# A change to a kernel

A Trainium2 kernel in Tile. Each change is traced through the code before it is run; then its result is given, and at the end why.

## The inputs

From the reference program:

~~~python
D_MODEL = 1024
BATCH = 1
SEQ = 1024
DEPTH = 2
CHUNK = 64
N_A_LAYERS = DEPTH // 2
N_B_LAYERS = DEPTH - N_A_LAYERS
GMLP_BLOCK = 128
GMLP_WIDTH = D_MODEL
GMLP_GROUPS = 8
GMLP_GROUP_DIM = GMLP_WIDTH // GMLP_GROUPS
N_HEADS = 16
HEAD_DIM = D_MODEL // N_HEADS
LEFT_CHUNKS = 8
BAND = (LEFT_CHUNKS + 1) * CHUNK
PAD = LEFT_CHUNKS * CHUNK
REL_CLIP = 128
REL_SIZE = 2 * REL_CLIP + 1
D_FF = ((8 * D_MODEL // 3 + 127) // 128) * 128
CONV_WIDTH = 3
EPS = 1e-6
NEG_INF = -1e30
kernel_name = "hybrid_gmlp_chunkattn_yoco_convffn"
_drawn_inputs = setup_inputs
def setup_inputs(seed: int = 0) -> dict:
    key = jax.random.key(seed)
    ks = jax.random.split(key, 20)
    nrm = lambda k, shape, s: jax.random.normal(k, shape, jnp.float32) * s
    gain = lambda k, shape: 1.0 + nrm(k, shape, 0.02)
    HD = N_HEADS * HEAD_DIM
    return {
        "x": nrm(ks[0], (BATCH, SEQ, D_MODEL), 1.0),
        "a_norm_g": gain(ks[1], (N_A_LAYERS, D_MODEL)),
        "a_w_in": nrm(ks[2], (N_A_LAYERS, D_MODEL, 2 * GMLP_WIDTH), D_MODEL ** -0.5),
        "a_v_norm_g": gain(ks[3], (N_A_LAYERS, GMLP_WIDTH)),
        "a_w_s": nrm(ks[4], (N_A_LAYERS, GMLP_GROUPS, GMLP_BLOCK, GMLP_BLOCK), GMLP_BLOCK ** -0.5),
        "a_b_s": 1.0 + nrm(ks[5], (N_A_LAYERS, GMLP_GROUPS, GMLP_BLOCK), 0.01),
        "a_w_out": nrm(ks[6], (N_A_LAYERS, GMLP_WIDTH, D_MODEL), GMLP_WIDTH ** -0.5),
        "kv_norm_g": gain(ks[7], (D_MODEL,)),
        "w_kv": nrm(ks[8], (D_MODEL, 2 * HD), D_MODEL ** -0.5),
        "b_norm_g": gain(ks[9], (N_B_LAYERS, D_MODEL)),
        "b_w_q": nrm(ks[10], (N_B_LAYERS, D_MODEL, HD), D_MODEL ** -0.5),
        "b_rel_bias": nrm(ks[11], (N_B_LAYERS, N_HEADS, REL_SIZE), 0.5),
        "b_w_o": nrm(ks[12], (N_B_LAYERS, HD, D_MODEL), HD ** -0.5),
        "f_norm_g": gain(ks[13], (DEPTH, D_MODEL)),
        "f_w_in": nrm(ks[14], (DEPTH, D_MODEL, 2 * D_FF), D_MODEL ** -0.5),
        "f_conv_w": nrm(ks[15], (DEPTH, CONV_WIDTH, 2 * D_FF), CONV_WIDTH ** -0.5),
        "f_conv_b": nrm(ks[16], (DEPTH, 2 * D_FF), 0.01),
        "f_w_down": nrm(ks[17], (DEPTH, D_FF, D_MODEL), D_FF ** -0.5),
        "final_norm_g": gain(ks[18], (D_MODEL,)),
    }
def setup_inputs(seed=0):
    import zlib
    import numpy as np
    out = dict(_drawn_inputs(seed))
    spreads = {}
    factors = {'a_norm_g': 2.825,
     'a_v_norm_g': 6.2,
     'a_b_s': 8.0,
     'kv_norm_g': 8.0,
     'b_norm_g': 8.0,
     'f_norm_g': 3.267,
     'f_conv_b': 6.822,
     'final_norm_g': 8.412,
     'b_rel_bias': 3.492}
    for name, (base, spread) in spreads.items():
        noise = np.random.default_rng([zlib.crc32(name.encode()), seed]).standard_normal(out[name].shape)
        drawn = base * np.exp(spread * noise) if base else spread * noise
        out[name] = __import__('jax').numpy.asarray(drawn.astype(out[name].dtype))
    for name, factor in factors.items():
        out[name] = (out[name] * factor).astype(out[name].dtype)
    return out
~~~

## The kernel

This version passes the check below. Parts that the changes do not touch are left out, as marked.

~~~python
from contextlib import ExitStack
from itertools import chain, cycle
import numpy as np
import concourse.bass as bass
import concourse.tile as tile
from concourse import mybir
from concourse._compat import with_exitstack
F32 = mybir.dt.float32
F32R = mybir.dt.float32r
AF = mybir.ActivationFunctionType
ALU = mybir.AluOpType
AX = mybir.AxisListType
PSUM = bass.MemoryType.PSUM
DRAM = bass.MemoryType.DRAM
P = 128
T = 1024
D = 1024
H = 512
KD = D // P
NB = T // P
FF = 2816
# ... lines 22 to 28 stand in the diff
C_AG, C_VG, C_KVG, C_BG, C_FG = 0, 8, 16, 24, 32
C_CW = 48
C_CB = C_CW + 2 * 3 * 2 * NF
C_B256 = C_CB + 2 * 2 * NF
C_N = C_B256 + NH
def f32(ap):
    return ap.bitcast(F32)
@with_exitstack
def trunk(ctx: ExitStack, tc: tile.TileContext, x, a_win, a_wv, a_wst, a_bs, a_wout, w_kv, w_q, w_o,
          f_win, f_wdown, bias, cst, consts, fgain, out):
    nc = tc.nc
    V, S, G = nc.vector, nc.scalar, nc.gpsimd
    ctx.enter_context(tc.manual_schedule(engines={mybir.EngineType.PE}))
    clock, pending, inside = [0.0], [], [False]
    behind = {}
    def tick(n=H):
        clock[0] += max(n / 2400, 0.107) + 0.0025
        if inside[0]:
            return
        inside[0] = True
        while pending and pending[0][0] <= clock[0]:
            pending.pop(0)[2]()
        inside[0] = False
    def put_off(us, fn):
        pending.append((clock[0] + us, len(pending), fn))
        pending.sort(key=lambda e: e[0])
    def catch_up():
        while pending:
            pending.pop(0)[2]()
    cp = ctx.enter_context(tc.tile_pool(name="cp", bufs=1))
    yp = ctx.enter_context(tc.tile_pool(name="yp", bufs=16))
    wp = ctx.enter_context(tc.tile_pool(name="wp", bufs=4))
    dp = ctx.enter_context(tc.tile_pool(name="dp", bufs=1, space=DRAM))
    psum = {}
    def open_psum(n, bufs, small=4):
        psum["ctx"], psum["n"] = ExitStack(), n
        psum["a"] = psum["ctx"].enter_context(tc.tile_pool(name="pj", bufs=bufs, space=PSUM, reuse_waits="tile"))
        open_small(small)
    def open_small(bufs=4):
        psum["s"] = psum["ctx"].enter_context(tc.tile_pool(name="sm", bufs=bufs, space=PSUM, reuse_waits="tile"))
    raws = {}
    def open_raw(bufs):
        raws["ctx"] = ExitStack()
        raws["p"] = raws["ctx"].enter_context(tc.tile_pool(name="wr", bufs=bufs, reuse_waits="tile"))
    def new_raw(shape, name="raw"):
        return raws["p"].tile(shape, F32, tag="raw", name=name)
    def open_places():
        psum["ctx"], psum["turn"] = ExitStack(), ExitStack()
        psum["up"], psum["gate"] = [None] * 2, [None] * 2
        for i, ctx, side in ((0, "ctx", "right"), (1, "turn", "left")):
            pool = psum[ctx].enter_context(tc.tile_pool(name=f"pl{i}", bufs=1, space=PSUM, side=side, reuse_waits="tile"))
# ... lines 80 to 86 left out
    def psS(name):
        if "banks" in psum:
            return next(psum["banks"])
        return psum["s"].tile([P, H], F32, tag="ps", name=name)
    cc = cp.tile([P, C_N], F32, name="cc")
    ident = cp.tile([P, P], F32, name="ident")
# ... lines 93 to 95 left out
    nc.scalar.dma_start(cc, cst)
    G.memset(ones, 1.0)
    ones_r = cp.tile([P, P], F32R, name="ones_r")
    S.copy(ones_r, ones)
    G.memset(mhalf, -0.5)
    def col(c):
        return cc[:, c:c + 1]
    def split(hi, lo, src, eng=V):
        behind[S] = S.copy(hi, src)
        return eng.tensor_tensor(lo, src, f32(hi), op=ALU.subtract)
    class Halves:
        def __init__(self, tiles):
            self.tiles = [t.rearrange("p (k c) -> p k c", c=P) for t in tiles]
        def __getitem__(self, i):
# ... lines 110 to 123 stand in the diff
        for i in range(2):
            split(*ws[i], raw.rearrange("p k c -> p (k c)")[:, halves[i]], lo if lo and i else V)
        return tuple(Halves(t) for t in zip(*ws))
    def proj(ps, w, xs):
        for _ in products(ps, w, xs, range(KD), KD - 1):
            pass
    def products(ps, w, xs, ks, last, first=0):
        wh, wl = w
        n = ps.shape[1]
        for k in ks:
            while xs[k] is None:
                pending.pop(0)[2]()
            nc.tensor.matmul(ps, wh[:, k, :], xs[k][0], start=k == first, stop=False)
            tick(n)
            yield
            nc.tensor.matmul(ps, wl[:, k, :], xs[k][0], start=False, stop=False)
            tick(n)
            yield
        for k in ks:
            nc.tensor.matmul(ps, wh[:, k, :], xs[k][1], start=False, stop=k == last)
            tick(n)
            yield
    halves = [slice(0, H), slice(H, T)]
    def rstd_of(sums, n, pool):
        v = pool.tile([P, NB], F32, tag="st", name="st")
        r = pool.tile([P, NB], F32, tag="st", name="st")
        behind["mean"] = V.tensor_scalar(v[:, :n], sums, 1.0 / D, EPS, op0=ALU.mult, op1=ALU.add)
        behind[G] = G.tensor_tensor(r[:, :n], v[:, :n], mhalf[:, :n], op=ALU.pow)
# ... lines 152 to 160 left out
        rr = pool.tile([P, NB], F32R, tag="st", name="rr")
# ... lines 162 to 170 left out
    def square_sum(acc, h, m, pool, cs=slice(0, H), apart=False, eng=(2,)):
        if m < 2:
            acc.append(pool.tile([P, H], F32, tag="acc", name="acc", bufs=accs[0]))
# ... lines 174 to 182 left out
        (G if m in eng else V).tensor_tensor(a, a, sq, op=ALU.add)
        if m == KD - 2 and not (apart and cs.start):
            V.tensor_tensor(a, a, acc[1][:, cs], op=ALU.add)
    def rstd_rows(acc, pool, then, cs=slice(0, H)):
# ... lines 187 to 195 left out
    def new_y():
        return yp.tile([P, H], F32R, tag="yh", name="yh"), yp.tile([P, H], F32R, tag="yl", name="yl")
    class Row:
        def __init__(self, parts):
            self.parts = parts
# ... lines 201 to 206 left out
    def norm(h, acc, t, X):
        def scale(r):
            bc = spread(r, npl, S)
            def tile_k(k):
                y = h[k][:, halves[t]]
                V.tensor_tensor(y, y, bc, op=ALU.mult)
                X[f"B{1 + k // 4}{1 + t}"][k % 4] = b = new_y()
                split(*b, y, V if k % 2 else G)
            def sums(k):
                (y11, y12), (y21, y22) = [[h[i][:, hs] for hs in halves] for i in (k, k + 4)]
                V.tensor_tensor(y11, y12, y11, op=ALU.subtract)
                V.tensor_tensor(y12, y22, y12, op=ALU.subtract)
                V.tensor_tensor(y22, y22, y11, op=ALU.subtract)
                G.tensor_tensor(y21, y21, y22, op=ALU.subtract)
            for i in range(KD):
                put_off(0.9 * i, lambda k=(i + 4 * t) % KD: tile_k(k))
            if t:
                for k in range(4):
                    put_off(7.5 + 2.2 * k, lambda k=k: sums(k))
        put_off(9.0 if t else 8.5, lambda: rstd_rows(acc, npl, lambda r: put_off(2.9 if t else 6.0, lambda: scale(r))))
    LEFT = {1: "A11", 2: "A12", 3: "S4", 4: "A22", 5: "S1", 6: "S2", 7: "S3"}
    RIGHT = {1: "B11", 2: "B21", 3: "B22", 4: "T4", 5: "T1", 6: "T2", 7: "T3"}
# ... lines 229 to 231 left out
    def new_t():
        return tuple(tpool["p"].tile([P, H], F32R, tag=n, name=n) for n in ("th", "tl"))
    def norm_first(h, acc, gain, X, waits=(4.0, 6.0), lo=None):
# ... lines 235 to 243 left out
        put_off(waits[0], lambda: rstd_rows(acc, npl, lambda r: put_off(waits[1], lambda: scale(r))))
    def norm_second(h, acc, gain, X, wait=3.6):
        def scale(r):
# ... lines 247 to 249 left out
            def part(n, k, new, y, eng=V):
                X[n][k] = b = new()
                split(*b, y, eng)
            def row(work, parts):
                for k, fn in enumerate(work):
                    fn(k)
                    if k:
                        parts(k - 1)
                parts(len(work) - 1)
# ... lines 259 to 276 left out
        put_off(wait, lambda: rstd_rows(acc, npl, lambda r: put_off(3.2, lambda: scale(r))))
# ... lines 278 to 297 left out
    h_ctx = ExitStack()
    hp = h_ctx.enter_context(tc.tile_pool(name="hp", bufs=1, side="right", reuse_waits="tile"))
    npool_ctx = ExitStack()
    npl = npool_ctx.enter_context(tc.tile_pool(name="npl", bufs=3, side="right", reuse_waits="tile"))
    h_all, h = new_h(hp)
    hsave = [dp.tile([KD, P, T], F32, name=f"hsave{i}") for i in range(3)]
# ... lines 304 to 308 left out
    X = new_x()
    accs[0] = 3
    a_ctx, v_ctx, u_ctx = ExitStack(), ExitStack(), ExitStack()
    a1 = a_ctx.enter_context(tc.tile_pool(name="a1", bufs=1, reuse_waits="tile"))
    a2 = a_ctx.enter_context(tc.tile_pool(name="a2", bufs=2, reuse_waits="tile"))
    cw = v_ctx.enter_context(tc.tile_pool(name="cw", bufs=7, reuse_waits="tile"))
    a8 = v_ctx.enter_context(tc.tile_pool(name="a8", bufs=8, reuse_waits="tile"))
    ax = v_ctx.enter_context(tc.tile_pool(name="ax", bufs=2, reuse_waits="tile"))
    ws = a1.tile([P, KD, 2 * P], F32R, name="ws")
    bsb = a1.tile([P, KD, P], F32, name="bsb")
    ys = [[None] * KD, [None] * KD]
# ... lines 320 to 322 left out
        def __init__(self, t):
            self.t, self.held = t, None
            self.st = a2.tile([P, 4], F32, tag="xst", name="xst")
            self.st2 = a2.tile([P, 4, 2], F32, tag="xst2", name="xst2")
            self.vst = a2.tile([P, 4, 2], F32, tag="vst", name="vst")
            self.vms = a2.tile([P, 4], F32, tag="vms", name="vms")
            self.xs = [[None] * 2 for _ in range(4)]
# ... lines 330 to 370 left out
        def norm(self):
            V.tensor_reduce(self.vms, self.vst, axis=AX.X, op=ALU.add)
            vr[self.t] = rstd_of(self.vms, 4, npl)
    class Columns:
        def __init__(self, c):
            self.cs, self.w, self.raw = halves[c], [None] * KD, {}
        def load(self, k, raw=None):
# ... lines 378 to 380 left out
        def split(self, k, lo=V):
            self.w[k] = new_w() if k == KD - 1 else tuple(cw.tile([P, H], F32R, tag=n, name=n) for n in ("ch", "cl"))
            split(*self.w[k], self.raw[k], lo)
    def by_tile(ps, t, n, c, ks=range(KD)):
# ... lines 385 to 391 left out
        for _ in range(n):
# ... lines 393 to 402 left out
    todo = []
# ... lines 404 to 467 left out
    a3 = u_ctx.enter_context(tc.tile_pool(name="a3", bufs=2, reuse_waits="tile"))
# ... lines 469 to 492 left out
        rows = [a3.tile([P, T], F32, tag="sr", name="sr") for _ in range(2)]
# ... lines 494 to 524 left out
    def out_a(after):
        psum["ctx"], psum["turn"] = ExitStack(), ExitStack()
        bank = {}
        for b, ctx, side in (("b", "ctx", "right"), ("a", "turn", "left")):
            pool = psum[ctx].enter_context(tc.tile_pool(name=f"po{b}", bufs=1, space=PSUM, side=side, reuse_waits="tile"))
            bank[b] = [pool.tile([P, H], F32, tag=f"o{i}", name="ops") for i in range(4)]
        with tc.tile_pool(name="dxa", bufs=4, reuse_waits="tile") as dx, \
                tc.tile_pool(name="dua", bufs=2, side="right", reuse_waits="tile") as du:
# ... lines 533 to 536 left out
            places = cycle([new_raw] * 4 + [lambda shape: dx.tile(shape, F32, tag="raw", name="raw")] * 4)
# ... lines 538 to 571 left out
                    s1[m] = du.tile([P, H], F32, tag="s1", name="s1", bufs=4)
# ... lines 573 to 610 left out
    def ffn(l, X):
        gs = {n: dp.tile([P, NP, H], F32, name=f"g{n}{l}") for n in RIGHT.values()}
        ds = {f"S{i}": dp.tile([P, NP, H], F32, name=f"dS{i}{l}") for i in range(1, 5)}
# ... lines 614 to 617 left out
        tpool["p"] = left.enter_context(tc.tile_pool(name=f"tp{l}", bufs=12, reuse_waits="tile"))
        f = {"a": left.enter_context(tc.tile_pool(name=f"fa{l}", bufs=4, reuse_waits="tile"))}
# ... lines 620 to 622 left out
        def open_right():
            catch_up()
            npool_ctx.close()
            f["S"] = right.enter_context(tc.tile_pool(name=f"fS{l}", bufs=4, side="right", reuse_waits="tile"))
# ... lines 627 to 637 left out
        def load(j):
            raw = [new_raw([P, KD, P]) for _ in range(2)]
# ... lines 640 to 643 left out
        def make():
# ... lines 645 to 655 left out
            src = block_sum(blocks[j], p if x else LEFT[p], lambda: f["S"].tile([P, H], F32, tag="S", name="S"), V)
# ... lines 657 to 664 left out
        def conv(j, part):
            src, c = state[j]["ps"][part], part * NF + j
            cw = C_CW + (l * 3) * 2 * NF + c
            state[j]["a"][part] = a = f["a"].tile([P, T], F32, tag="a", name="a")
# ... lines 669 to 686 left out
        def down_sums(q):
            rows = [next(rings["d"]) for _ in range(2)]
# ... lines 689 to 694 left out
        for n, (j, p, x) in enumerate(steps):
# ... lines 696 to 699 left out
            st = state[j]
# ... lines 701 to 743 left out
    def down(l, gs, ds, hold, after, aside={}):
        wd = f_wdown[l].rearrange("(q e p) c -> p q e c", e=2, p=P)
        with tc.tile_pool(name=f"dx{l}", bufs=4, reuse_waits="tile") as dx, \
                tc.tile_pool(name=f"du{l}", bufs=2, side="right", reuse_waits="tile") as du, ExitStack() as entry:
# ... lines 748 to 750 left out
            ready, raw, sets = [], {}, [0]
            end = 4 if l else 1
            def load(p, q):
                n = min(2, NP - q)
                g, d = (dx.tile([P, 2, H], F32, tag="raw", name="raw") if (sets[0] % 4 >= 2) != (sets[0] >= 20) else new_raw([P, 2, H])
                        for _ in range(2))
                sets[0] += 1
                src = {1: wd[:, q:q + n, 0, halves[0]], 2: wd[:, q:q + n, 1, halves[0]],
# ... lines 759 to 764 left out
            def make():
# ... lines 766 to 773 left out
                for parts, src in ((w, d), (x, g)):
                    with tc.issue_after(order[S].ins) if S in order else ExitStack(), \
                            tc.issue_after(order[V].ins):
                        order[V] = split(*parts, src)
                    order[S] = behind[S]
                ready.append((w, x))
            order = {V: behind["turn"]}
            s1, acc = [None] * 4, [[], []]
            def whole(p, m, ps, cs=slice(0, H), sums=None):
                (h11, h12), (h21, h22) = ([h[i][:, hs] for hs in halves] for i in (m, m + 4))
                if p == 1:
                    s1[m] = du.tile([P, H], F32, tag="s1", name="s1", bufs=4)
                    S.copy(s1[m], ps)
                    return
                if p in (6, 7):
# ... lines 789 to 795 stand in the diff
                behind["h"] = V.tensor_tensor(x, ps[:, cs], x, op=ALU.add)
                if not l:
                    (nc.scalar if t else nc.sync).dma_start(hsave[1][m + 4 * (p in (5, 4)), :, halves[t]], x)
                square_sum(sums or acc[t], x, k, npl, cs, bool(sums))
            accs[0] = 4
            bank = {b: [psum[n][i][:, hs] for hs in halves for n in ("up", "gate")] for i, b in enumerate("ab")}
            for n, (p, q) in enumerate(steps):
                while len(ready) < min(n + 4, len(steps)):
                    make()
                if n in range(8, 24, 2):
                    k = n // 2 - 4
                    for hs in halves:
                        nc.sync.dma_start(h[k][:, hs], hold[k, :, hs])
# ... lines 809 to 825 left out
                if n == len(steps) - end and l:
                    for cs in (slice(0, H // 2), slice(H // 2, H)):
                        sums = list(acc[1])
                        for m in range(4):
                            whole(p, m, tiles(m, range(n, n + end), cs), cs, sums)
                        after(1, sums, cs)
                    continue
                for m in range(4):
                    tiles(m, [n])
                ready[n] = True
                if q < NP - 1:
                    continue
                for m in range(4):
                    whole(p, m, bank[b][m])
                if p == 4:
                    del psum["banks"]
                    psum["turn"].close()
                    open_small()
# ... lines 844 to 851 stand in the diff
        hp = h_ctx.enter_context(tc.tile_pool(name="hb", bufs=1, side="right", reuse_waits="tile"))
        h_all, h = new_h(hp)
        open_n(l)
    def open_n(l):
        nonlocal npool_ctx, npl
        npool_ctx = ExitStack()
        npl = npool_ctx.enter_context(tc.tile_pool(name=f"nd{l}", bufs=3, side="right", reuse_waits="tile"))
    gs, ds = ffn(0, X)
    open_n(0)
    vd = [dp.tile([NB, P, D], F32, name=f"v{n}") for n in ("hi", "lo")]
    va = {f"S{i}": dp.tile([4, P, H], F32, name=f"vA{i}") for i in range(1, 5)}
    X = {n: [None] * 4 for n in ("B11", "B21", "B12", "B22")}
    def value_rows(n, k, width=KD):
        return w_kv[KD + n:KD + n + width, :, k, :].rearrange("m p c -> p m c")
    def value_sums(k):
        rows = [vs.tile([P, T], F32, tag="vr", name="vr") for _ in range(2)]
# ... lines 868 to 887 stand in the diff
            w = wv[p, k] = tuple(vw.tile([P, H], F32R, tag=n, name=n) for n in ("vwh", "vwl"))
            n = LEFT[p]
            if n in va:
                nc.sync.dma_start(raw, va[n][k])
                split(*w, raw)
                return
            i, k = 4 * int(n[1]) - 4, k + 4 * int(n[2]) - 4
            nc.sync.dma_start(raw.rearrange("p (m c) -> p m c", c=P), value_rows(i, k, 4))
            c = col(C_KVG + k)
            S.activation(w[0], raw, AF.Copy, scale=c)
            V.scalar_tensor_tensor(w[1], raw, c, f32(w[0]), op0=ALU.mult, op1=ALU.subtract)
        def operand(p, m):
            n, ms = RIGHT[p], slice(m * P, (m + 1) * P)
            if n in X:
                return [tuple(a[:, ms] for a in X[n][k]) for k in range(4)]
            return [tuple(a[:, k, :] for a in xt[p, m]) for k in range(4)]
# ... lines 904 to 907 left out
        def out(n, t, m, src, eng=V):
            hi, lo = (npl.tile([P, H], F32R, tag="acc", name=a, bufs=4) for a in ("vh", "vl"))
# ... lines 910 to 916 left out
        def whole(p, m, ps):
# ... lines 918 to 921 left out
            elif p == 3:
                V.tensor_tensor(x[m], ps, s1[m], op=ALU.add)
            elif p == 6:
                V.tensor_tensor(x[m], ps, x[m], op=ALU.add)
            elif p == 7:
                V.tensor_tensor(s1[m], ps, s1[m], op=ALU.add)
            elif p == 5:
                out(1, 1, m, added(ps, s1[m]), G)
                out(0, 1, m, added(ps, x[m]))
            else:
                out(1, 0, m, added(ps, s1[m]))
        todo = [(p, k) for p in order for k in range(4)]
        steps = [(p, m) for p in order for m in range(4)]
# ... lines 935 to 941 stand in the diff
            if n + 2 < len(steps):
                tee(*steps[n + 2])
            if p not in (2, 7):
                bank[m] = psA("v")
            while RIGHT[p] in X and None in X[RIGHT[p]] or RIGHT[p] in TEES and (p, m) not in xt:
                pending.pop(0)[2]()
            for k, (xh, xl) in enumerate(operand(p, m)):
                wh, wl = wv[p, k]
                for i, (a, b) in enumerate(((xh, wh), (xh, wl), (xl, wh))):
                    nc.tensor.matmul(bank[m], a, b, start=p not in (2, 7) and k == i == 0, stop=k == 3 and i == 2,
# ... lines 952 to 985 stand in the diff
            for hs in halves:
# ... lines 987 to 1025 stand in the diff
    def psO(name):
        return psum["a"].tile([P, H], F32, tag="po", name=name)
    def psP(name):
        return psum["a"].tile([P, H], F32, tag="pr", name=name)
    def load_o(k, t, pool=None, at=None):
        os_[t][k] = oh, ol = at or (tuple(pool.tile([P, H], F32R, tag=n, name=n, bufs=KD - 2) for n in ("oh", "ol")) if pool
                                    else new_y())
        nc.sync.dma_start(f32(oh), osave[0, k, :, halves[t]])
        behind["o"] = nc.sync.dma_start(f32(ol), osave[1, k, :, halves[t]])
    hr = {}
    with tc.tile_pool(name="b1", bufs=1, reuse_waits="tile") as b1, \
            tc.tile_pool(name="b2", bufs=2, reuse_waits="tile") as b2, \
            tc.tile_pool(name="b3", bufs=3, reuse_waits="tile") as b3:
# ... lines 1039 to 1046 stand in the diff
        def heads():
            order = [(p, what) for p in range(1, KD) for what in "qk"]
            w = w1["q"]
            for n, (p, what) in enumerate(order):
                nw = w1["k"] if n == 0 else weights(*order[n + 1]) if n + 1 < len(order) else None
                for t in range(2):
                    yield from operand(p, what, w, t)
                w = nw
        def stage_v(hd):
# ... lines 1056 to 1094 stand in the diff
                self.hd, self.c, self.bt, self.done = hd, hd % 2, bt, done
                self.po = [None, None]
                self.p = {}
            def score(self, kb):
                c, bt = self.c, self.bt
                nq = min(5, NB - kb)
                n2 = min(2, nq)
                ks = slice(kb * P, (kb + 1) * P)
                q0 = kb * P
                pf = b3.tile([P, 5 * P], F32, tag="p", name="p")
                n2 *= P
                n = nq * P
                def product(a, b):
# ... lines 1108 to 1145 left out
        class Pair:
            def __init__(self, p):
                self.p = p
                self.o, self.den = [None, None], [None, None]
            def done(self, c, t, po):
                own, oth = rows[c]
                if c == 0:
                    self.o[t] = b2.tile([P, H], F32, tag="o", name="o")
                    self.den[t] = b2.tile([P, H], F32, tag="den", name="den")
                p = self.p
                if p < LAST:
                    row = slice(oth.start, oth.start + 1)
# ... lines 1158 to 1164 left out
                o, den = self.o[t], self.den[t]
# ... lines 1166 to 1170 left out
                def piece(i):
                    cs = slice(i * P, (i + 1) * P)
# ... lines 1173 to 1179 left out
                def turned():
# ... lines 1181 to 1186 left out
                    put_off(waits[1], scale)
                def scale():
# ... lines 1189 to 1195 left out
                    put_off(2.5 if p < LAST - 1 else 0, store)
                def store():
                    nc.sync.dma_start(osave[0, p, :, halves[t]], f32(oh))
                    nc.sync.dma_start(osave[1, p, :, halves[t]], f32(ol))
                if p == LAST:
                    for i in range(4):
                        put_off(0, lambda i=i: piece(i))
                    return
                waits = (8.0, 8.0) if stays else (9.0, 9.0 if p < LAST - 1 else 6.5)
                few = b2.tile([P, 8], F32, tag="few", name="few")
                nc.sync.dma_start(few.rearrange("p (c a) -> p c a", c=2), dens[p][t][0].rearrange("c (p a) -> p c a", a=4))
                put_off(waits[0], turned)
        open_psum(H, 2)
# ... lines 1209 to 1228 stand in the diff
        def load_hr(i):
            place = f32(bt.tile([P, T], F32R, tag=("thi", "tlo")[i % 2], name="hr"))
            for j in range(2):
                hr[2 * i + j] = place[:, halves[j]]
# ... lines 1233 to 1249 stand in the diff
            else:
                n = 4 + (s % 4 == 3)
            if s == ends:
                for _ in fill:
                    pass
                for k in range(LAST - 2):
# ... lines 1256 to 1262 stand in the diff
                m = loads[s]
# ... lines 1264 to 1281 stand in the diff
            for _ in range(n // 2):
                next(fill, None)
# ... lines 1284 to 1291 stand in the diff
            for _ in range(n - n // 2):
                next(fill, None)
            if mx:
                for b in end.get(i, ()):
# ... lines 1296 to 1323 stand in the diff
                            nc.sync.dma_start(h[k][:, halves[1]], hsave[1][k, :, halves[1]])
                else:
                    ps = psP("wo")
                    proj(ps, ws[m], os_[t])
                add = V.tensor_tensor(h[m][:, halves[t]], ps, h[m][:, halves[1]] if t else hr[m], op=ALU.add)
                if m == 5:
                    behind["res"] = add
                nc.sync.dma_start(hsave[2][m, :, halves[t]], h[m][:, halves[t]])
# ... lines 1332 to 1337 stand in the diff
    def back(n, i, j):
        ps = psS("fin")
        c0 = n * H + i * P
        for k in range(4):
            nc.tensor.transpose(ps[:, k * P:(k + 1) * P], h[4 * j + k][:, c0:c0 + P], ident)
            tick(0)
        return ps
    def store(n, i, j, o, queue=nc.sync):
        queue.dma_start(out[n * H + i * P:n * H + (i + 1) * P, halves[j]], o)
    def new_o():
        return yp.tile([P, H], F32, tag="yh", name="o")
    gained = []
    def final(n, acc, cs=slice(0, H)):
# ... lines 1351 to 1355 left out
        def rows(r, i, j):
# ... lines 1357 to 1360 left out
        def gain(i):
# ... lines 1362 to 1376 left out
    gs, ds = ffn(1, X)
# ... lines 1378 to 1410 left out
    ], axis=1)
# ... lines 1412 to 1428 left out
def kernel(**inputs):
# ... lines 1430 to 1433 left out
    for name, a in arrays_of(inputs).items():
        a = np.ascontiguousarray(a)
        arrays[f"in_{name}"] = a
        args.append(nc.dram_tensor(f"in_{name}", a.shape, mybir.dt.from_np(a.dtype), kind="ExternalInput").ap())
    args.append(nc.dram_tensor("out_0", (T, D), F32, kind="ExternalOutput").ap())
# ... lines 1439 to 1442 left out
~~~

## The check

Each version is built for the chip and then run in the instruction-level simulator with its race detector on. The run must end, and the outputs must be finite and agree with the reference within bounds. A version can fail by a data race, a semaphore race, a deadlock, NaN or inf, wrong values, a read of memory that it has not written, or a refusal by the build. The simulator fills memory that was never written with NaN and refuses most reads of bytes that still belong to an earlier tile. Tile gives a tile its slot at its first write; tiles of one tag take their slots in the order in which the code first writes them, while other ready work may be reordered; a deadlock over slots is found when the kernel is built.

## Change 1, to the kernel above

~~~diff
--- before.py
+++ after.py
@@ -22,7 +22,7 @@
 NF = FF // P
 NP = NF // 2
 NH = 16
-START = 75
+START = 56
 LAG = 2
 EPS = 1e-6
 NEG = -1e30
@@ -110,14 +110,14 @@
             return self.tiles[i[1] // 4][i[0], i[1] % 4, i[2]]
     def new_w():
         return wp.tile([P, H], F32R, tag="whi", name="whi"), wp.tile([P, H], F32R, tag="wlo", name="wlo")
-    def load_w(src, gain=None, pool=None, new=None, lo=None, raw=None):
+    def load_w(src, gain=None, pool=None, new=None, lo=None, raw=None, at=None):
         raw = new_raw([P, KD, P]) if raw is None else raw
         nc.sync.dma_start(raw, src)
         if gain is not None:
             with tc.issue_after(behind[G].ins):
                 G.tensor_tensor(raw, raw, cc[:, gain:gain + KD].unsqueeze(2).broadcast_to([P, KD, P]), op=ALU.mult)
-        if pool:
-            w = tuple(pool.tile([P, T], F32R, tag=n, name=n).rearrange("p (k c) -> p k c", c=P) for n in ("whi", "wlo"))
+        if at:
+            w = tuple(a.rearrange("p (k c) -> p k c", c=P) for a in at)
             split(*w, raw, lo or V)
             return w
         ws = [(new or new_w)() for _ in range(2)]
@@ -789,7 +789,7 @@
                     u = du.tile([P, H], F32, tag="u", name="u")
                     V.tensor_tensor(u, ps, s1[m], op=ALU.add)
                     for x in ((h12,) if p == 6 else (h21, h22)):
-                        G.tensor_tensor(x, x, u, op=ALU.add)
+                        behind["adds"] = G.tensor_tensor(x, x, u, op=ALU.add)
                     return
                 x, t, k = {2: (h11, 0, m), 5: (h22, 1, m), 4: (h21, 0, m + 4), 3: (h12, 1, m + 4)}[p]
                 x = x[:, cs]
@@ -844,8 +844,7 @@
                 if p in (4, 3):
                     after(int(p == 3), acc[int(p == 3)])
         accs[0] = 2
-        if l:
-            raws["ctx"].close()
+        raws["ctx"].close()
     def open_h(l):
         nonlocal h_ctx, h_all, h
         h_ctx = ExitStack()
@@ -868,20 +867,23 @@
         for j in range(2):
             nc.sync.dma_start(rows[j].rearrange("p (m c) -> p m c", c=P), value_rows(0, k + 4 * j))
             c = C_KVG + k + 4 * j
-            G.tensor_tensor(rows[j], rows[j], cc[:, c:c + 1].broadcast_to([P, T]), op=ALU.mult)
+            with tc.issue_after(behind["adds"].ins):
+                G.tensor_tensor(rows[j], rows[j], cc[:, c:c + 1].broadcast_to([P, T]), op=ALU.mult)
         A = {f"A{n + 1}{j + 1}": rows[j][:, halves[n]] for n in range(2) for j in range(2)}
         for n in va:
             nc.sync.dma_start(va[n][k], block_sum(A, n, lambda: vs.tile([P, H], F32, tag="vS", name="vS", bufs=8), G))
     with tc.tile_pool(name="vs", bufs=4, side="right", reuse_waits="tile") as vs:
-        down(0, gs, ds, hsave[0], lambda t, acc: norm(h, acc, t, X), {28 + 9 * k: lambda k=k: value_sums(k) for k in range(4)})
+        down(0, gs, ds, hsave[0], lambda t, acc: norm(h, acc, t, X), {46 + 7 * k: lambda k=k: value_sums(k) for k in range(4)})
     close_psum()
     def weights(p, what, raw=None):
         return load_w(w_q[p] if what == "q" else w_kv[p], C_BG if what == "q" else C_KVG, raw=raw)
     TEES = {"T1": (0, 0), "T2": (1, 1), "T3": (0, 1), "T4": (1, 0)}
     def values():
         order = (1, 2, 3, 6, 7, 5, 4)
-        pairs = [new_raw([P, 2, H]) for _ in range(4)]
-        s1, x = ([r[:, j, :] for r in pairs] for j in range(2))
+        pairs = [new_raw([P, 2, H]) for _ in range(2)]
+        s1 = [r[:, j, :] for r in pairs for j in range(2)]
+        x4 = vx.tile([P, 4, H], F32, tag="x", name="x", bufs=1)
+        x = [x4[:, m, :] for m in range(4)]
         bank, wv, xt = [None] * 4, {}, {}
         def weight(p, k):
             raw = vx.tile([P, H], F32, tag="raw", name="raw")
@@ -935,7 +937,7 @@
         for _ in range(4):
             weight(*todo.pop(0))
         for n, (p, m) in enumerate(steps):
-            if p in (2, 6) and m == 0:
+            if p in (2, 6, 4) and m == 0:
                 yield
             if todo:
                 weight(*todo.pop(0))
@@ -952,34 +954,12 @@
                                      skip_group_check=True)
                     tick()
             whole(p, m, bank[m])
-    open_psum(H, 4, 2)
-    hold_ctx = ExitStack()
-    hold = hold_ctx.enter_context(tc.tile_pool(name="qk", bufs=2, space=PSUM, reuse_waits="tile"))
-    ys = [X["B11"], X["B12"]]
-    with tc.tile_pool(name="vt", bufs=4, reuse_waits="tile") as vt, tc.tile_pool(name="vx", bufs=5, reuse_waits="tile") as vx, \
-            tc.tile_pool(name="vw", bufs=8, reuse_waits="tile") as vw:
-        raw2 = [vx.tile([P, KD, P], F32, tag="w", name="raw", bufs=1) for _ in range(1)][0]
-        w2 = {what: weights(0, what, raw2) for what in "qk"}
-        ps2 = {(what, 0): hold.tile([P, H], F32, tag="q", name="qk") for what in "qk"}
-        for t, _ in enumerate(values()):
-            ys[t] = X["B11"] + X["B21"] if t == 0 else X["B12"] + X["B22"]
-            for what in "qk":
-                if t:
-                    ps2[what, 1] = psS("qk")
-                proj(ps2[what, t], w2[what], ys[t])
-        w1 = {what: weights(1, what, raw2) for what in "qk"}
-        catch_up()
-    raws["ctx"].close()
-    npool_ctx.close()
-    h_ctx.close()
+    rows = [(slice(0, 64), slice(64, P)), (slice(64, P), slice(0, 64))]
+    b0_ctx, bt_ctx = ExitStack(), ExitStack()
     open_raw(3)
-    osave = dp.tile([2, KD, P, T], F32, name="osave")
-    dens = [[[dp.tile([2, H], F32, name=f"{n}{p}{t}") for n in ("den", "rden")] for t in range(2)] for p in range(KD - 1)]
-    rows = [(slice(0, 64), slice(64, P)), (slice(64, P), slice(0, 64))]
-    bt_ctx, b0_ctx = ExitStack(), ExitStack()
-    bt = bt_ctx.enter_context(tc.tile_pool(name="bt", bufs=3, reuse_waits="tile"))
     b0 = b0_ctx.enter_context(tc.tile_pool(name="b0", bufs=1, reuse_waits="tile"))
     QE, QS, KM, KS = ([b0.tile([P, T], F32R, name=f"{n}0")] for n in ("qe", "qs", "km", "ks"))
+    mr0 = b0.tile([NB, P], F32R, name="mr0")
     def constant_rows(c, places):
         oth = rows[c][1]
         for tl, off in ((QE[c], P), (KM[c], P + T)):
@@ -987,39 +967,100 @@
                 e = places()
                 nc.sync.dma_start(e[oth], consts[oth, off + hs.start:off + hs.stop])
                 S.copy(tl[oth, hs], e[oth])
-    parts = {}
-    def operand(p, what, w, t):
-        hs = halves[t]
-        if t == 0:
-            parts[p, what] = [bt.tile([P, T], F32R, tag=f"t{n}", name=f"t{n}") for n in ("hi", "lo")]
-        hi, lo = parts[p, what]
-        if p == 0:
-            ps = ps2[what, t]
+    parts = {(0, what): [dp.tile([P, T], F32, name=f"{what}0{n}") for n in ("hi", "lo")] for what in "qk"}
+    def part(what, hi, lo, ps):
+        if what == "q":
+            S.mul(hi, ps, 0.125)
+            V.scalar_tensor_tensor(lo, ps, 0.125, f32(hi), op0=ALU.mult, op1=ALU.subtract)
         else:
-            ps = psP("qkv")
-            yield from products(ps, w, ys[t], range(KD), LAST)
-        if what == "q":
-            S.mul(hi[:, hs], ps, 0.125)
-            V.scalar_tensor_tensor(lo[:, hs], ps, 0.125, f32(hi[:, hs]), op0=ALU.mult, op1=ALU.subtract)
-        else:
-            S.copy(hi[:, hs], ps)
-            V.tensor_tensor(lo[:, hs], ps, f32(hi[:, hs]), op=ALU.subtract)
-    def stage(hd, cs):
+            S.copy(hi, ps)
+            V.tensor_tensor(lo, ps, f32(hi), op=ALU.subtract)
+    def stage(hd, cs, what="mes"):
         p, c = divmod(hd, 2)
         own, oth = rows[c]
         q, k = parts[p, "q"], parts[p, "k"]
-        G.memset(f32(QE[c][own.stop % P:own.stop % P + 1, cs]), 0.0)
-        for dst, src in ((KM[c][own], k[0]), (QE[c][own], q[0]), (QS[c][own], q[0]), (QS[c][oth], q[1]),
-                         (KS[c][own], k[1]), (KS[c][oth], k[0])):
-            nc.sync.dma_start(f32(dst[:, cs]), f32(src[own, cs]))
-    def first(what, t):
-        for _ in operand(0, what, None, t):
-            pass
-    for t in range(2):
-        for what in "qk":
-            first(what, t)
-        stage(0, halves[t])
-    hold_ctx.close()
+        if "e" in what:
+            G.memset(f32(QE[c][own.stop % P:own.stop % P + 1, cs]), 0.0)
+        for n, dst, src in (("m", KM[c][own], k[0]), ("e", QE[c][own], q[0]), ("s", QS[c][own], q[0]), ("s", QS[c][oth], q[1]),
+                            ("s", KS[c][own], k[1]), ("s", KS[c][oth], k[0])):
+            if n in what:
+                src = src[own, cs]
+                nc.sync.dma_start(f32(dst[:, cs]), src if src.dtype == F32 else f32(src))
+    class Max:
+        def __init__(self, hd, bt, ma, mb, mr, junk):
+            self.hd, self.c, self.bt, self.ma, self.mb, self.mr, self.junk = hd, hd % 2, bt, ma, mb, mr, junk
+        def block(self, b):
+            c, bt, ma, mb = self.c, self.bt, self.ma, self.mb
+            q = QE[c][:, b * P:(b + 1) * P]
+            n2 = 1 if b == 0 else 2
+            k0 = max(b - 4, 0)
+            ps = psS("mx")[:, 0:n2 * P]
+            nc.tensor.matmul(ps, q, KM[c][:, (b + 1 - n2) * P:(b + 1) * P], start=True, stop=True)
+            tick(ps.shape[1])
+            V.tensor_tensor_reduce(self.junk()[:, :n2 * P], ps, bt[:, (2 - n2) * P:2 * P], 1.0, -3e38, op0=ALU.add, op1=ALU.max,
+                                   accum_out=mb[:, b:b + 1])
+            if b >= 2:
+                ps = psS("mx")[:, 0:(b - 1 - k0) * P]
+                nc.tensor.matmul(ps, q, KM[c][:, k0 * P:(b - 1) * P], start=True, stop=True)
+                tick(ps.shape[1])
+                V.reduce_max(ma[:, b:b + 1], ps, axis=AX.X)
+            if b == NB - 1:
+                V.scalar_tensor_tensor(mb[:, 2:], ma[:, 2:], col(C_B256 + self.hd), mb[:, 2:], op0=ALU.add, op1=ALU.max)
+        def row(self):
+            row = 64 if self.c == 0 else 0
+            ps = psS("mr")
+            nc.tensor.transpose(ps[0:NB, 0:P], self.mb, ident)
+            tick(0)
+            mr = self.mr()
+            S.copy(mr, ps[0:NB, 0:P])
+            behind["row"] = nc.sync.dma_start(f32(QE[self.c][row:row + 1, :]), f32(mr))
+    def load_bias(n, hd, tile):
+        nc.sync.dma_start(tile, bias[hd][:, 2 * P * n:2 * P * (n + 1)])
+        return tile
+    open_psum(H, 4)
+    with tc.tile_pool(name="vt", bufs=3, reuse_waits="tile") as vt, tc.tile_pool(name="vx", bufs=3, reuse_waits="tile") as vx, \
+            tc.tile_pool(name="vw", bufs=6, reuse_waits="tile") as vw:
+        w2 = {what: weights(0, what) for what in "qk"}
+        put_off(8.0, lambda: constant_rows(0, lambda: npl.tile([P, H], F32, tag="f", name="e")))
+        ys = [None] * 2
+        def first_max():
+            place = h_all[1, 1]
+            mx = Max(0, load_bias(1, 0, place[:, 0, 0:2 * P]), place[:, 1, 0:NB], place[:, 1, NB:2 * NB], lambda: mr0,
+                     lambda: place[:, 2, 0:2 * P])
+            for b in range(NB):
+                put_off(3.0 + 1.4 * b, lambda b=b: mx.block(b))
+            put_off(16.0, mx.row)
+        for t, _ in enumerate(values()):
+            if t == 2:
+                for hs in halves:
+                    stage(0, hs, "s")
+                continue
+            ys[t] = X["B11"] + X["B21"] if t == 0 else X["B12"] + X["B22"]
+            for what in "qk":
+                ps = psS("qk")
+                proj(ps, w2[what], ys[t])
+                both = [npl.tile([P, H], F32R, tag="acc", name=f"{what}{n}", bufs=4) for n in ("hi", "lo")]
+                part(what, *both, ps)
+                for d, a in zip(parts[0, what], both):
+                    nc.sync.dma_start(d[:, halves[t]], f32(a))
+            stage(0, halves[t], "me")
+            if t:
+                raw1 = new_raw([P, KD, P])
+                w1 = {what: weights(1, what, raw1) for what in "qk"}
+                put_off(12.0, first_max)
+        catch_up()
+    npool_ctx.close()
+    h_ctx.close()
+    osave = dp.tile([2, KD, P, T], F32, name="osave")
+    dens = [[[dp.tile([2, H], F32, name=f"{n}{p}{t}") for n in ("den", "rden")] for t in range(2)] for p in range(KD - 1)]
+    bt = bt_ctx.enter_context(tc.tile_pool(name="bt", bufs=3, reuse_waits="tile"))
+    def operand(p, what, w, t):
+        hs = halves[t]
+        ps = psP("qkv")
+        yield from products(ps, w, ys[t], range(KD), LAST)
+        if t == 0:
+            parts[p, what] = [bt.tile([P, T], F32R, tag=f"t{n}", name=f"t{n}") for n in ("hi", "lo")]
+        part(what, *(a[:, hs] for a in parts[p, what]), ps)
     close_psum()
     LAST = KD - 1
     os_ = [[None] * KD, [None] * KD]
@@ -1039,8 +1080,8 @@
         for place, n in ((QE, "qe"), (QS, "qs"), (KM, "km"), (KS, "ks")):
             place.append(b1.tile([P, T], F32R, name=f"{n}1"))
         VH, VL = ([b1.tile([P, NB, P], F32R, name=f"{n}{c}") for c in range(2)] for n in ("vh", "vl"))
+        put_off(7.0, lambda: constant_rows(1, lambda: b2.tile([P, H], F32, tag="o", name="e")))
         for c in range(2):
-            constant_rows(c, lambda: b2.tile([P, H], F32, tag="o", name="e"))
             oth = rows[c][1]
             G.memset(f32(VH[c][:, :, oth]), 1.0)
             G.memset(f32(VL[c][:, :, oth]), 0.0)
@@ -1056,39 +1097,12 @@
             for dst, a in zip((VH, VL), vd):
                 nc.sync.dma_start(f32(dst[hd % 2][:, :, rows[hd % 2][0]]),
                                   a[:, :, hd * 64:(hd + 1) * 64].rearrange("b p c -> p b c"))
-        class Max:
-            def __init__(self, hd):
-                self.hd, self.c = hd, hd % 2
-                self.bt = b2.tile([P, 512], F32, tag="bias", name="bias")
-                behind["bias"] = nc.sync.dma_start(self.bt, bias[hd])
-                self.ma = b2.tile([P, NB], F32, tag="ma", name="ma")
-                self.mb = b2.tile([P, NB], F32, tag="mb", name="mb")
-            def block(self, b):
-                c, bt, ma, mb = self.c, self.bt, self.ma, self.mb
-                q = QE[c][:, b * P:(b + 1) * P]
-                n2 = 1 if b == 0 else 2
-                k0 = max(b - 4, 0)
-                ps = psS("mx")[:, 0:n2 * P]
-                nc.tensor.matmul(ps, q, KM[c][:, (b + 1 - n2) * P:(b + 1) * P], start=True, stop=True)
-                tick(ps.shape[1])
-                junk = b1.tile([P, 2 * P], F32, tag="junk", name="junk")
-                V.tensor_tensor_reduce(junk[:, :n2 * P], ps, bt[:, 512 - n2 * P:512], 1.0, -3e38, op0=ALU.add, op1=ALU.max,
-                                       accum_out=mb[:, b:b + 1])
-                if b >= 2:
-                    ps = psS("mx")[:, 0:(b - 1 - k0) * P]
-                    nc.tensor.matmul(ps, q, KM[c][:, k0 * P:(b - 1) * P], start=True, stop=True)
-                    tick(ps.shape[1])
-                    V.reduce_max(ma[:, b:b + 1], ps, axis=AX.X)
-                if b == NB - 1:
-                    V.scalar_tensor_tensor(mb[:, 2:], ma[:, 2:], col(C_B256 + self.hd), mb[:, 2:], op0=ALU.add, op1=ALU.max)
-            def row(self):
-                row = 64 if self.c == 0 else 0
-                ps = psS("mr")
-                nc.tensor.transpose(ps[0:NB, 0:P], self.mb, ident)
-                tick(0)
-                mr = b2.tile([NB, P], F32R, tag="mr", name="mr")
-                S.copy(mr, ps[0:NB, 0:P])
-                behind["row"] = nc.sync.dma_start(f32(QE[self.c][row:row + 1, :]), f32(mr))
+        def new_max(hd):
+            st = [b2.tile([P, NB], F32, tag=n, name=n) for n in ("ma", "mb")]
+            return Max(hd, bm.pop(hd), *st, lambda: b2.tile([NB, P], F32R, tag="mr", name="mr", bufs=1),
+                       lambda: b1.tile([P, 2 * P], F32, tag="junk", name="junk"))
+        def new_bias(n, hd):
+            return load_bias(n, hd, b2.tile([P, 2 * P], F32, tag=f"bias{n}", name="bias"))
         marks = [None] * 3
         class Head:
             def __init__(self, hd, bt, done):
@@ -1209,20 +1223,17 @@
         for hs in halves:
             stage(1, hs)
         stage_v(0)
-        mx = Max(0)
-        for b in range(NB):
-            put_off(6.5 + 0.8 * b, lambda b=b: mx.block(b))
-        put_off(14.0, mx.row)
+        bs, bm = {0: new_bias(0, 0)}, {1: new_bias(1, 1)}
         fill = heads()
         early = 0
         while pending or early < START:
             next(fill)
             early += 1
         def output(todo):
-            for m, ks, bank in todo:
+            for m, ks, bank, aside in todo:
                 ps = bank("wo")
-                yield from products(ps, ws[m], os_[0], ks, ks[-1] if ks[-1] < LAST - 1 else None, ks[0])
-                if ks[-1] < LAST - 1:
+                yield from products(ps, ws[m], os_[0], ks, ks[-1] if aside else None, ks[0])
+                if aside:
                     V.tensor_tensor(hr[m], ps, hr[m], op=ALU.add)
                 else:
                     outs[m] = ps
@@ -1233,17 +1244,17 @@
                 with tc.issue_after(behind["row"].ins):
                     nc.sync.dma_start(hr[2 * i + j], hsave[1][2 * i + j, :, halves[0]])
         outs, head, waiting, ws = {}, None, [], {}
-        loads = {100: 2, 102: 3, 106: 4, 109: 5, 112: 0, 116: 1}
+        loads = {100: 2, 102: 3, 106: 4, 109: 5, 112: 0, 115: 1, 118: 6, 122: 7}
         left = 2 * 6 * KD * LAST - early
         ends = 13 * NB
-        mid, end = {2: (1,), 3: (3,), 4: (5,), 5: (7,)}, {1: (0,), 2: (2,), 3: (4,), 4: (6,)}
+        mid, end = {1: (1,), 2: (3,), 3: (5,), 4: (7,)}, {0: (0,), 1: (2,), 2: (4,), 3: (6,)}
         for s in range(NH * NB):
             hd, i = divmod(s, NB)
             p, c = divmod(hd, 2)
             if i == 0:
                 if c == 0:
                     pair = Pair(p)
-                head = Head(hd, mx.bt, pair.done)
+                head = Head(hd, bs.pop(hd), pair.done)
                 mx = None
             if s < ends:
                 n = left * (s + 1) // ends - left * s // ends
@@ -1256,7 +1267,8 @@
                     load_o(k, 0)
                 for i2 in (1, 2):
                     load_hr(i2)
-                fill = output([(m, range(LAST - 2), psP) for m in (2, 3, 4, 5)] + [(m, range(LAST), psP) for m in (0, 1)])
+                fill = output([(m, range(LAST - 2), psP, True) for m in (2, 3, 4, 5)] +
+                              [(m, range(LAST), psP, False) for m in (0, 1)])
             if s == ends + 6:
                 load_o(LAST - 2, 0)
             if s in loads:
@@ -1264,18 +1276,21 @@
                 with ExitStack() as after:
                     for ins in marks:
                         after.enter_context(tc.issue_after(ins.ins))
-                    ws[m] = load_w(w_o[m], new=None if s < ends else new_y)
+                    ws[m] = load_w(w_o[m], new=None if s < ends else new_y, at=None if m < 6 else (QE[0], KM[0]) if m == 7 else
+                                   [bt.tile([P, T], F32R, tag=n, name=n) for n in ("thi", "tlo")])
             if s == NH * NB - 6:
                 for i2 in (0, 3):
                     load_hr(i2)
             head.score(i)
             waiting.append((head, i))
             if i == 0 and hd + 1 < NH:
-                mx = Max(hd + 1)
+                mx = new_max(hd + 1)
                 if hd:
-                    with tc.issue_after(behind["bias"].ins):
-                        stage(hd + 1, halves[1])
+                    stage(hd + 1, halves[1])
             if i == LAG + 1 and hd + 1 < NH:
+                bs[hd + 1] = new_bias(0, hd + 1)
+                if hd + 2 < NH:
+                    bm[hd + 2] = new_bias(1, hd + 2)
                 stage_v(hd + 1)
             if i == 6 and hd + 2 < NH:
                 stage(hd + 2, halves[0])
@@ -1284,8 +1299,8 @@
             if hd + 1 < NH:
                 for b in mid.get(i, ()):
                     mx.block(b)
-                if i == (6 if p < LAST - 1 else 5):
-                    put_off(0.5 if p < LAST - 1 else 2.0, mx.row)
+                if i == 5:
+                    put_off(0.5, mx.row)
             if len(waiting) > LAG:
                 h0, b = waiting.pop(0)
                 h0.value(b)
@@ -1296,28 +1311,27 @@
                     mx.block(b)
         for _ in fill:
             pass
-        fill = output([(m, range(LAST - 2, LAST), psS) for m in (2, 3, 4, 5)])
+        two = range(LAST - 2, LAST)
+        fill = output([(7, range(LAST), psS, True), *((m, two, psS, False) for m in (2, 3, 4)), (6, range(LAST), psO, False),
+                       (5, two, psS, False)])
         for h0, b in waiting:
-            for _ in range(12):
+            for _ in range(14):
                 next(fill)
             h0.value(b)
         for _ in fill:
             pass
         catch_up()
-    b0_ctx.close()
     open_h("b")
     X = new_x()
     with tc.tile_pool(name="wo", bufs=2, reuse_waits="tile") as wop:
-        ws = [ws[m] for m in range(6)] + [load_w(w_o[m], pool=wop) for m in range(6, KD)]
-        both = [bt.tile([P, T], F32R, tag=n, name=n) for n in ("thi", "tlo")]
         for k in range(KD):
-            load_o(k, 1, wop, [a[:, halves[k]] for a in both] if k < 2 else None)
+            load_o(k, 1, wop, [(QS, KS)[k][0][:, hs] for hs in halves] if k < 2 else None)
         for t in range(2):
             acc = []
             for m in range(KD):
-                if t == 0 and m < len(outs):
-                    ps = outs[m]
-                    for _ in products(ps, ws[m], os_[0], [LAST], LAST):
+                if t == 0:
+                    ps = outs.get(m) or psP("wo")
+                    for _ in products(ps, ws[m], os_[0], [LAST], LAST, 0 if m in outs else LAST):
                         pass
                     if m == 5:
                         for k in range(KD):
@@ -1332,6 +1346,7 @@
                 square_sum(acc, h[m][:, halves[t]], m, npl)
             (norm_second if t else norm_first)(h, acc, C_FG + KD, X)
     bt_ctx.close()
+    b0_ctx.close()
     raws["ctx"].close()
     close_psum()
     fg = []
~~~

### Trace

1. Inventory, in diff order.
   - `START` goes from 75 to 56.
   - `load_w` takes `at` in place of `pool`.
   - `behind["adds"]` is recorded in `down`.
   - `raws` closes after every `down`.
   - `value_sums` is ordered behind `adds`, and its steps become 46, 53, 60, 67.
   - `values` takes two `raw` pairs plus `x4`, and gains a yield at p=4.
   - `b0`, `mr0`, `Max` and the `part`/`stage` helpers move ahead of `values`. The parts of p=0 become DRAM tiles, and head 0's maxima run inside `values`, with scratch in `h_all[1, 1]`.
   - `vt`, `vx`, `vw` shrink to 3, 3, 6. PSUM becomes 4+4 banks.
   - `constant_rows(1)` is put off 7 us.
   - Bias splits into `bias0` and `bias1`.
   - The max blocks run one step earlier. Output blocks 6 and 7 move into the drain, with `w_o[6]` in `bt` tiles, `w_o[7]` in `QE[0]`, `KM[0]`, and second-half operands in `QS[0]`, `KS[0]`.

2. `behind["adds"]`: is it set before step 46? `wd` pairs blocks by q, and the old keys reached 55, so there are 11 steps per product and 77 in all. It is set after p=6 or p=7. If those are within the first four products they end by step 44. The `steps` order is left out; 46 fits it. Both the adds and the guarded multiply are on GpSimd, and the edge points forward in program order.

3. `raws["ctx"].close()` for l=0: `dx` is closed by then, and the old code closed this pool later with no lasting left-side pool printed between. `open_raw(3)` follows before any `new_raw`. At the end the order is `bt`, `b0`, `raws`, the reverse of opening.

4. Raw slots in `values`, three of 4 KiB: w2 q takes slot 0, w2 k slot 1, pair 0 slot 2, and pair 1 takes slot 0 once q has split. `raw1` takes slot 1 once k has split. `s1` has 2×2 entries and `x4` has four, so m=0..3 is covered. No cycle: the weight splits wait for no later matmul.

5. `vw` with 6 bufs: at step 4p+2, weight 4p+6 is written and needs the slot of weight 4p, freed only by the matmuls of step 4p+3. Do those matmuls need anything behind that write? Their weights 4p..4p+3 come earlier, and `tee(*steps[n + 2])` for 4p+3 is called at 4p+1. The wait on `X` can pop later work, but that has other tags, and ready work may pass a blocked write on ScalarE and VectorE. PE, in manual order, meets nothing blocked. `vt` with 3 holds steps n, n+1, n+2: exactly three.

6. `w1` needs four `wp` slots held by `w2`. It is called at t=1 after both second projections, so the releases precede it.

7. PSUM during `values`: four `psA` banks and four `ps` banks make eight. Each "qk" or "mx" tile is drained by VectorE or ScalarE before reuse.

8. `h_all[1, 1]` as scratch: is T2 (`TEES["T2"] = (1, 1)`) still unread? `first_max` runs 12 us after the t=1 yield. A step is 12 matmuls at 0.2158 us, so p=6 lasts 10.4 us and all its tees, two steps ahead, are called by then. `sums(k)`, the last writers, are due about 26 us after `down`, while the yield is near 41. Tile orders the write-after-read. Bias, `ma`/`mb` and junk lie in rows 0, 1, 2 of the quadrant, apart. Each `mb` column is written by `accum_out`, and `ma[:, 2:]` by blocks 2 to 7, before the final combine.

9. `constant_rows(0)` is put off 8.0; the first yield comes after 48 matmuls, 10.4 us. So row 64 of `QE[0]` gets the constants first and then the zero from `stage`. The row of maxima is put off 16.0, after block 7 at 12.8, and `catch_up()` is inside the pools.

10. `constant_rows(1)` is different. `stage(1, hs)` (p=0, c=1) sits right after `open_psum(H, 2)`, and the constants come 7 us of matmuls later, so row 0 of `QE[1]`, zeroed by `G.memset`, is overwritten by row 0 of `consts`. Head 1's maxima then use that row. If it is zero there, nothing changes; otherwise head 1's maxima shift. The array is in left-out lines, so this stays open. It is traced before head 0, because `while pending or early < START` drains it, and the row DMA of head 1 comes later still. Other constant rows are disjoint from `own`.

11. DRAM parts: `part` writes `npl` tiles, `nc.sync.dma_start(d[:, halves[t]], f32(a))` stores them, and `stage` reads the same dp tile, so Tile puts the semaphore between. The Trainium skill says queue order would not suffice, and the tracked dependence supplies the wait. The "s" stage at t=2 reads both halves, both written by then.

12. Bias: `bs[hd+1]` and `bm[hd+2]` are made at i=3; `bs.pop` and `bm.pop` of them both come at the next i=0. Two bufs each suffice. The max slice `(2 - n2) * P : 2 * P` of columns 256..511 equals the old `512 - n2 * P : 512`. Head's use of `bt` is left out.

13. Max schedule: i=0 block 0; i=1 blocks 1, 2; i=2 3, 4; i=3 5, 6; i=4 block 7; row at i=5. Eight blocks, each once, before the row.

14. Late weights: at s=118 `thi`/`tlo` hold parts 7q and 7k (last read at s=112) and one `hr` tile; w6 and the `hr` tile of s=122 take the freed slots, three each. At s=122 `QE[0]` and `KM[0]` were last read by head 14 at s=119. `QS[0]`, `KS[0]` likewise.

15. Drain: block 7 has 21 yields, blocks 2, 3, 4 six each, block 6 21, block 5 six: 66, above the 28 `next` calls. Banks: 7 in `ps` is drained into `hr[7]`, then 2, 3, 4, and 5 reuses its slot; 6 takes a `po` bank only after both remaining values. The final product of 7 has `first=LAST` so it starts afresh in `psP`, while the others have `first=0` and only add. `hr[7]` then carries k=0..6. Each sum is complete.

16. Space: in `values`, `raws`+`b0`+`vt`+`vx`+`vw` is 12+16.5+12+14+24 = 78.5 KiB. The old total was near 78 if `raws` had four slots; that count and `npl` are left out, so no total can be formed. In the output phase 16 KiB of `wop` is traded for `b0`; the attention bias nets zero.

17. Weighing: no printed line shows a certain fault. The riskiest new access is the scratch in `h_all[1, 1]`, closed by the 12 us delay of `first_max` and the tee lead. Next is row 0 of `consts` for head 1, open. A space refusal is smaller. The forecast is a pass.

Verdict before the run: it passes the check (chance of passing: 75 in 100).

### Result

The version passed the check. It also gave the right result on a Trainium2 chip.

## Why change 1 passed

A near version read memory that it had not written, or went out of bounds:

~~~text
RuntimeError: Attempt to read data for sbuf tensor thi_11357 (id: 2034) accessed memory that's potentially conflicting with
  - thi_10455 (line 1060, id: 1887)
~~~

From that version to this one:

~~~diff
--- before.py
+++ after.py
@@ -23,5 +23,5 @@
 NP = NF // 2
 NH = 16
-START = 50
+START = 56
 LAG = 2
 EPS = 1e-6
@@ -1057,8 +1057,8 @@
     def operand(p, what, w, t):
         hs = halves[t]
+        ps = psP("qkv")
+        yield from products(ps, w, ys[t], range(KD), LAST)
         if t == 0:
             parts[p, what] = [bt.tile([P, T], F32R, tag=f"t{n}", name=f"t{n}") for n in ("hi", "lo")]
-        ps = psP("qkv")
-        yield from products(ps, w, ys[t], range(KD), LAST)
         part(what, *(a[:, hs] for a in parts[p, what]), ps)
     close_psum()
~~~

The tightest place is the pacing of projections that `START = 56` sets. One pair takes 96 `next(fill)` calls, and the second half of its k part is written on call 96p + 1. `stage(hd + 1, halves[1])` reads that half at s = 16p − 8, before that step's fills, when `early + left * s // ends` calls have been made. With 56, `left` is 616. Pair 4 has 56 + 331 = 387 against 385, pair 5 has 482 against 481, and pair 6 has 577 against 577. Pair 7 is covered by `for _ in fill` at `s == ends`.

With the near version's 50, `left` is 622. Pair 4 then has 50 + 334 = 384 against 385, so the half is read before it is written. Its bytes still belong to an earlier `thi`, as the message says. It names two `thi` tiles, and line 1060 is that version's `parts[p, what]` line. The pair is likely k of pair 4 on the slot of q of pair 3, given `bufs=3`.

The rule, that most reads of bytes of an earlier tile are refused, comes from the check's description, and the message shows it for this read; the counts come from the code. The moved `parts` line changes none of them; its effect alone is not run.

The trace in hindsight. The forecast was right, but no step decided the real risk: step 1 lists `START`, step 10 quotes it only for the draining of `pending`, and no step counts the calls that it paces, so the zero margin at pair 6 went unseen. Step 17 instead ranks the scratch in `h_all[1, 1]` first. No step's conclusion is false here: the recounted figures agree (66 yields against 28, eight max blocks, 78.5 KiB, 12.8 us). Step 8 is loose in one date: the 12 us of `first_max` run from the end of the t=1 projections, 10.4 us after that yield, and its argument still holds. Step 2 rested on the left-out `steps`, step 8 on an estimated time for `sums`, step 12 on left-out use of `bt`, step 16 on left-out counts. The pass settles the doubts on space and on row 0 of `consts` for head 1, at least within the check's bounds.

To carry over. When a constant that paces interleaved production changes, count the producer calls made before each consumer's read, for every pair, since floor division can leave a later pair one call short.
